# A change to a kernel

A Trainium2 kernel in raw Bass. Each change is traced through the code before it is run; then its result is given, and at the end why.

## The inputs

From the reference program:

~~~python
D_MODEL = 1024
BATCH = 1
SEQ = 256
DEPTH = 1
N_HEADS = 8
HEAD_DIM = 64
ATTN_WIDTH = N_HEADS * HEAD_DIM
KV_RANK = 128
IDX_HEADS = 8
IDX_DIM = 64
TOPK_MAX = 256
Q_BLOCK = 128
CHUNK = 128
GMLP_GROUPS = 4
GMLP_GROUP_DIM = 128
GMLP_WIDTH = GMLP_GROUPS * GMLP_GROUP_DIM
NUM_BUCKETS = 32
MAX_DISTANCE = 128
N_GROUPS = 4
EXPERTS_PER_GROUP = 8
N_EXPERTS = N_GROUPS * EXPERTS_PER_GROUP
TOP_K_INNER = 2
D_FF_EXPERT = 256
EPS = 1e-6
IN_SIZES = (ATTN_WIDTH, KV_RANK, IDX_HEADS * IDX_DIM, IDX_DIM, IDX_HEADS, GMLP_WIDTH, GMLP_WIDTH, D_MODEL, D_MODEL)
IN_COLS = ATTN_WIDTH + KV_RANK + IDX_HEADS * IDX_DIM + IDX_DIM + IDX_HEADS + 2 * GMLP_WIDTH + 2 * D_MODEL
DEPTH_2 = 2
D_RG = D_MODEL
RG_HEADS = 8
RG_HEAD_DIM = D_RG // RG_HEADS
D_ML = D_MODEL
ML_HEADS = 4
ML_HEAD_DIM = D_ML // ML_HEADS
D_MIX = D_RG + D_ML
D_IN = 2 * D_RG + 3 * D_ML
CONV_WIDTH = 4
RG_C = 8.0
ML_CHUNK = 128
_drawn_inputs = setup_inputs
def setup_inputs(seed=0):
    out = dict(first_inputs(seed))
    for name, value in second_inputs(seed + 1).items():
        if name != "x":
            out[name + "_2"] = value
    return out
def setup_inputs(seed=0):
    import zlib
    import numpy as np
    out = dict(_drawn_inputs(seed))
    spreads = {}
    factors = {'kv_norm_g': 4.859,
     'ln_v_g': 8.0,
     'ln_v_b': 8.0,
     'b_spatial': 8.0,
     'norm2_g': 3.461,
     'router_group_b': 3.947,
     'router_expert_b': 3.647,
     'final_norm_g': 5.505,
     'norm_g_2': 8.0,
     'rg_conv_b_2': 6.334,
     'rg_w_a_2': 3.06,
     'rg_b_a_2': 8.0,
     'rg_b_x_2': 8.0,
     'ml_conv_b_2': 8.0,
     'ml_w_if_2': 8.0,
     'ml_norm_g_2': 8.0,
     'final_g_2': 2.854}
    for name, (base, spread) in spreads.items():
        noise = np.random.default_rng([zlib.crc32(name.encode()), seed]).standard_normal(out[name].shape)
        drawn = base * np.exp(spread * noise) if base else spread * noise
        out[name] = __import__('jax').numpy.asarray(drawn.astype(out[name].dtype))
    for name, factor in factors.items():
        out[name] = (out[name] * factor).astype(out[name].dtype)
    return out
~~~

## The kernel

This version passes the check below. Parts that the changes do not touch are left out, as marked.

~~~python
from contextlib import ExitStack
import numpy as np
import concourse.bass as bass
from concourse import mybir
F32 = mybir.dt.float32
ALU = mybir.AluOpType
ACT = mybir.ActivationFunctionType
AX = mybir.AxisListType
P = 128
T = 256
TT = T // P
D = 1024
KB = D // P
# ... lines 14 to 19 left out
EXPERTS = EG * EPG
FF = 256
EPS = 1e-6
LAYERS = 2
# ... lines 24 to 28 left out
CW = 256
# ... lines 30 to 37 stand in the diff
    first = {"S": 0, "H": FIXED, "L": FIXED + HEAVY}[kind] + G * len([k for k, _, _ in UNITS if k == kind])
    UNITS.append((kind, len(LOAD_RANKS), G))
    LOAD_RANKS += range(first, first + G)
NU = len(UNITS)
# ... lines 42 to 46 left out
C_Q, C_CKV, C_QI, C_KI, C_WI, C_U, C_V, C_GA, C_GB = 0, 512, 640, 1152, 1216, 1224, 1736, 2248, 3272
# ... lines 48 to 56 stand in the diff
        self.banks, self.done, self.free = banks, done, free
        self.put, self.got, self.names = 0, 0, {}
    def acquire(self, pe, name=None):
        n = self.put
        self.put += 1
        self.names[name] = n + 1
        if n >= len(self.banks):
            pe.wait_ge(self.free, n + 1 - len(self.banks))
        return self.banks[n % len(self.banks)]
# ... lines 66 to 70 left out
    def upto(self, name):
        return self.names[name]
    def bank(self, n):
        return self.banks[(n - 1) % len(self.banks)]
class Chain:
    def __init__(self, eng, sem):
        self.eng, self.sem, self.count = eng, sem, {}
    def skip(self, sem, n):
        self.count[sem.name] = self.count.get(sem.name, 0) + n
    def __call__(self, ins, sem=None):
        sem = sem or self.sem
        n = self.count.get(sem.name, 0) + 1
        self.count[sem.name] = n
        ins.then_inc(sem, 1)
        self.eng.wait_ge(sem, n)
def build(nc, a, out):
    with ExitStack() as ctx:
        def sb(name, shape):
            return ctx.enter_context(nc.sbuf_tensor(name, shape, F32))
        def sem(name):
            return ctx.enter_context(nc.semaphore(name))
        psum = [ctx.enter_context(nc.psum_tensor(f"bank{i}", [P, 512], F32)) for i in range(8)]
        ring = [sb(f"ring{i}", [P, KB * CW]) for i in range(RING)]
# ... lines 94 to 97 left out
        mxp = sb("mxp", [P, KB * XW])
        s0, s1, s2, s3, s4 = (sb(f"s{i}", [P, MLH * 2 * VW]) for i in range(5))
        z0, z1, s5, s6, s7 = (sb(n, [P, 2048]) for n in ("z0", "z1", "s5", "s6", "s7"))
# ... lines 101 to 117 left out
        rt_b = sb("rt_b", [P, EG + EXPERTS])
# ... lines 119 to 124 stand in the diff
        n4 = sb("n4", [P, 2, KB])
        lam = sb("lam", [P, 5, LAYERS, KB])
# ... lines 127 to 130 left out
        comb = sb("comb", [P, TT, EXPERTS])
# ... lines 132 to 156 left out
        tga = z0[:, :].rearrange("p (b t) -> p b t", b=KB)
# ... lines 158 to 172 left out
        wsT = oth_t[:, 512:1024].rearrange("p (g j) -> p g j", g=GROUPS)
# ... lines 174 to 181 stand in the diff
        he = z0[:, 1024:1024 + FF]
        heTs = z0[:, 1024 + FF:1024 + 2 * FF].rearrange("p (b s) -> p b s", b=2)
# ... lines 184 to 190 left out
        hTd = tmp[:, :].rearrange("p (b t) -> p b t", b=KB)
# ... lines 192 to 195 left out
        kcp = mxp[:, 1600:1728].rearrange("p (n e) -> p n e", n=4)
# ... lines 197 to 201 left out
        upto = mxp[:, 352:352 + P]
        adasum = rxp[:, 896:896 + 3 * CW].rearrange("p (q c) -> p q c", q=3)
        key = mxp[:, 1832:1832 + TT * EXPERTS].rearrange("p (t e) -> p t e", t=TT)
# ... lines 205 to 237 left out
        A = Banks(psum[0:4], sem("a_done"), sem("a_free"))
        B = Banks(psum[4:8], sem("b_done"), sem("b_free"))
        C = Banks(psum[4:6], sem("c_done"), sem("c_free"))
        slot_full = [sem(f"slot_full{i}") for i in range(RING + 12)]
        chunk_used = sem("chunk_used")
        s_act, s_dve, s_pool = sem("act_step"), sem("dve_step"), sem("pool_step")
        S = {n: sem(n) for n in (
# ... lines 245 to 253 left out
            "norm2_loaded", "routed", "most_ready", "slots_ready", "gather_done", "gather_ready", "combT_done",
# ... lines 255 to 261 stand in the diff
        chunks = []
        def add(*parts):
            chunks.append(parts)
        full = lambda t: t[:, :].rearrange("p (k c) -> p k c", k=KB)
        def colpart(lo, n):
            return lambda t: full(t)[:, :, lo:lo + n]
# ... lines 268 to 274 stand in the diff
                ada_chunks.append(len(chunks))
                add((full, cols_of(a["w_ada_2"][l], j * CW)))
        for c in (C_Q, C_QI, C_U, C_V):
            for j in range(2):
                add((full, cols_of(w_in, c + j * CW)))
                add_ada()
# ... lines 281 to 312 stand in the diff
                addt((full, cols_of(wi2, 3 * D + j * CW)))
            for j in range(4):
# ... lines 315 to 320 stand in the diff
        slots_of = ring + [t[:, 0:KB * CW] for t in (s0, s1, s2, s3, s4, s5, vaug_t, s6, s7, oth_t)] + \
            [hT[:, :, :].rearrange("p b t -> p (b t)"), rxp[:, 0:KB * CW]]
        moe_slots = [RING + i for i in range(8)] + [(NB1 + i) % RING for i in range(RING)] + \
# ... lines 324 to 343 stand in the diff
            state = {"n": 0, "free": 0, "ada": 0}
            def chunk(k=None):
                n = state["n"]
                state["n"] += 1
                pe.wait_ge(slot_full[slot[n]], fill_value[n])
# ... lines 349 to 367 left out
            def used(pool=A, mm=None):
                if mm is None:
                    chunk_free.append((pool.done, pool.put))
                else:
# ... lines 372 to 391 stand in the diff
            tr(b[:, 0:25], rowsA[0:25, :], 25).then_inc(B.done, 1)
# ... lines 393 to 472 left out
            def gate_job():
# ... lines 474 to 477 left out
                    gst["w"] = chunk()
# ... lines 479 to 485 stand in the diff
                    o = (h % 2) * 64
# ... lines 487 to 525 left out
            for j in range(4):
                w = chunk()
                for m in range(2):
# ... lines 529 to 535 stand in the diff
                pe.wait_ge(C.free, C.upto(f"xo{j}{tiles[-1]}"))
                b = pool.acquire(pe, f"xT{j}{tiles[-1]}")
# ... lines 538 to 549 left out
            for j in range(4):
# ... lines 551 to 558 left out
                        turn_x(A, j - 1, (0, 1))
# ... lines 560 to 573 stand in the diff
            pe.matmul(b[:, EXPERTS:2 * EXPERTS], upto, member[:, 1, :], start=True, stop=False)
            pe.matmul(b[:, EXPERTS:2 * EXPERTS], allone[:, :], member[:, 0, :], start=False, stop=True) \
# ... lines 576 to 587 left out
            def loaded(j, c):
                n = expert_chunk[j, c]
                pe.wait_ge(slot_full[slot[n]], fill_value[n])
                return slots_of[slot[n]]
# ... lines 592 to 597 left out
            def reorder_out():
                pe.wait_ge(S["kcT_ready"], 1)
                for n in range(4):
                    mm = pe.matmul(psum[6][:, n * EXPERTS:(n + 1) * EXPERTS], kcT[:, n, :], place, start=True, stop=True)
                mm.then_inc(S["kcp_done"], 1)
            def gather(u):
# ... lines 604 to 607 left out
                for hf in range(2):
                    if u >= 2:
                        pe.wait_ge(S["down_out"], u * 8 + (2 * hf - 10))
# ... lines 611 to 625 left out
            def gate_up_own(u):
                _, j0, G = UNITS[u]
                SL = P // G
                for c, done in ((0, S["gate_done"]), (1, S["gu_done"])):
                    wt = [full(loaded(j0 + g, c)) for g in range(G)]
                    for kb in range(KB):
                        if c == 0 and kb % 4 == 0:
                            pe.wait_ge(S["gather_ready"], u * 2 + (1 + kb // 4))
                        for g in range(G):
                            part = slice(g * SL, (g + 1) * SL)
                            mm = pe.matmul(psum[3][part, c * FF:(c + 1) * FF], hgT[:, kb, part], wt[g][:, kb, :],
# ... lines 637 to 642 stand in the diff
                pe.wait_ge(S["heT_ready"], u + 1)
                wt = [loaded(j0 + g, 2)[:, :].rearrange("p (k c) -> p k c", k=2) for g in range(G)]
# ... lines 645 to 654 left out
            def turn(u):
                pe.wait_ge(S["he_ready"], u + 1)
# ... lines 657 to 659 left out
            def mix(u):
                pe.wait_ge(S["ye_ready"], u * 2 + 2)
                pe.wait_ge(S["combT_ready"], u + 1)
                for r in range(4):
                    if u >= 1:
                        pe.wait_ge(S["down_out"], u * 8 + (2 * r - 6))
# ... lines 666 to 691 stand in the diff
# ... lines 692 to 695 left out
# ... lines 696 to 703 stand in the diff
                    if u + 1 < NU:
# ... lines 705 to 707 left out
            with pe.Else():
# ... lines 709 to 712 left out
                for kb in range(KB):
                    for tt in range(TT):
                        mm = tr(psum[4 + kb // 2][:, (kb % 2) * T + tt * P:(kb % 2) * T + (tt + 1) * P],
# ... lines 716 to 723 stand in the diff
            assert len(chunk_free) == L0
            pe.wait_ge(S["down_out"], 4 * EXPERTS)
            for l in range(LAYERS):
# ... lines 727 to 732 left out
                for j in range(4):
                    w = chunk()
# ... lines 735 to 740 stand in the diff
                    b = A.acquire(pe, f"ri{l}{h}")
# ... lines 742 to 744 left out
                for name in ("rz", "mx"):
                    for j in range(4):
                        w = chunk()
# ... lines 748 to 753 stand in the diff
                        b = A.acquire(pe, f"mo{l}{j}{tt}")
                        for kb in range(KB):
                            mm = pe.matmul(b[:, 0:CW], hT[:, kb, tt * P:(tt + 1) * P], w[:, kb, :],
# ... lines 757 to 764 stand in the diff
                    for h in range(MLH):
                        b = A.acquire(pe, f"{name}{l}{h}")
# ... lines 767 to 770 left out
# ... lines 771 to 776 stand in the diff
                wv2 = full(chunk())
# ... lines 778 to 889 left out
        def _(sp):
# ... lines 891 to 903 left out
            def load(n, parts):
                i = slot[n]
                if i in last_on:
                    sp.wait_ge(*chunk_free[last_on[i]])
                last_on[i] = n
                for dst, src in parts:
                    sp.dma_start(dst(slots_of[i]), src).then_inc(slot_full[i], 16)
# ... lines 911 to 914 left out
            def expert_part(e, c):
                kind = ("w_gate", "w_up", "w_down")[c]
                k = 2 if c == 2 else KB
                return (lambda t: t[:, :].rearrange("p (k c) -> p k c", k=k),
                        a[kind][0, e].rearrange("(p k) c -> p k c", p=P))
# ... lines 920 to 924 left out
            ids = {}
            for n, (j, c) in enumerate(expert_order):
# ... lines 927 to 937 stand in the diff
                sp.wait_ge(S["layer_done"], LAYERS + tt + 1)
# ... lines 939 to 941 left out
        def _(act):
# ... lines 943 to 955 left out
# ... lines 956 to 968 stand in the diff
# ... lines 969 to 1012 left out
            gates = [(tga, m) for m in range(KB)] + [(tgb, m) for m in range(KB)]
            def gate_job():
# ... lines 1015 to 1022 stand in the diff
# ... lines 1023 to 1031 left out
                if h >= 1:
                    g = h - 1
                    o = (g % 2) * 64
                    b = A.take(act)
# ... lines 1036 to 1043 stand in the diff
                step(f(squares_r, x[:, tt, j * CW:(j + 1) * CW], ACT.Square,
                       accum_out=part_sq[:, 4 * tt + j:4 * tt + j + 1]), S["ssq_ready"])
            for j in range(4):
                if j >= 1:
# ... lines 1048 to 1063 stand in the diff
                step(f(xg[:, tt, :], xg[:, tt, :], ACT.Copy, scale=small[:, 2 + tt:3 + tt]), S["xg_scaled"])
# ... lines 1065 to 1068 left out
            def gathered(u):
                for hf in range(2):
                    act.wait_ge(S["gather_done"], u * 2 + (hf + 1))
# ... lines 1072 to 1074 left out
                f(combT[:, u % 2, :], psum[2][:, 0:T], ACT.Copy).then_inc(S["combT_ready"], 1)
            def unit(u):
                _, j0, G = UNITS[u]
                act.wait_ge(S["gu_done"], j0 + G)
                f(thgs, psum[3][:, 0:FF], ACT.Tanh, scale=0.5).then_inc(S["tanh_gate"], 1)
                act.wait_ge(S["heT_done"], u + 1)
                f(heTs, psum[3][:, 0:2 * P].rearrange("p (b s) -> p b s", b=2), ACT.Copy).then_inc(S["heT_ready"], 1)
                if u + 1 < NU:
                    gathered(u + 1)
                for hf in range(2):
                    if hf == 0:
                        act.wait_ge(S["down_half"], u + 1)
                    else:
                        act.wait_ge(S["down_done"], (j0 + G) * 4)
                    f(ye[:, hf * 512:(hf + 1) * 512], psum[5 + hf][:, :], ACT.Copy).then_inc(S["ye_ready"], 1)
            def gate_tanh(e):
                act.wait_ge(S["gu_done"], e + 1)
                if e >= 2:
                    act.wait_ge(S["he_ready"], e - 1)
                f(thg[:, e % 2, :], psum[e % 2][:, :], ACT.Tanh, scale=0.5).then_inc(S["tanh_gate"], 1)
# ... lines 1095 to 1104 left out
            act.wait_ge(S["down_out"], 4 * EXPERTS)
# ... lines 1106 to 1111 left out
            for l in range(LAYERS):
# ... lines 1113 to 1117 left out
                for hf in range(2):
# ... lines 1119 to 1124 stand in the diff
                        act.wait_ge(S["mod_ready"], l + 1)
# ... lines 1126 to 1131 left out
                def silu_part(dst, th_dst, name):
                    for m in range(KB):
# ... lines 1134 to 1144 stand in the diff
                    act.wait_ge(S["mconv_ready"], l * KB + m + 1)
                    step(f(mth[:, m, :], mc[:, m, :], ACT.Tanh, scale=0.5), S["mtanh_ready"])
# ... lines 1147 to 1158 stand in the diff
                           scale=0.5), A.free)
# ... lines 1160 to 1178 left out
                def z_job():
# ... lines 1180 to 1182 left out
                    if m >= 2:
                        act.wait_ge(S["zm_ready"], l * KB + m - 1)
# ... lines 1185 to 1224 left out
        def _(v):
# ... lines 1226 to 1311 left out
            for tt in range(TT):
# ... lines 1313 to 1315 left out
                ins = tten(gv[:, tt, :], gv[:, tt, :], lnb, ALU.add)
                step(ins, S["vln_ready"]) if tt == 1 else step(ins)
            v.wait_ge(S["mask_ready"], 2)
            for h in range(HEADS):
# ... lines 1320 to 1327 left out
                for tt in range(TT):
# ... lines 1329 to 1332 left out
                    step(tsc(pn, pn, rt[:, 4 + tt:5 + tt], None, ALU.mult), S["prob_ready"])
# ... lines 1334 to 1351 stand in the diff
            for m in range(KB):
                b = B.take(v)
                step(stt(mtmp[:, 0, :], tga[:, m, :], 1.0, b[:, 0:T], ALU.add, ALU.mult), B.free)
# ... lines 1355 to 1368 stand in the diff
            roots_n["ssq"] += 4 * TT
# ... lines 1370 to 1410 left out
                      ALU.mult), B.free)
# ... lines 1412 to 1432 stand in the diff
            def slots(u):
                picks(u)
                pick_weights(u)
# ... lines 1436 to 1458 left out
            step(tten(rt[:, 0:1], rt[:, 0:1], rt[:, 1:2], ALU.max))
            b = B.take(v)
            step(v.tensor_copy(order[:, :], b[0:1, 0:EXPERTS]), B.free)
            step(v.tensor_copy(most[:, :], rt[:, 0:1]), S["most_ready"])
            slots(1)
            v.wait_ge(S["kcT_done"], 1)
            step(v.tensor_copy(kcT, psum[5][0:EXPERTS, :].rearrange("p (n t) -> p n t", n=4)), S["kcT_ready"])
            v.wait_ge(S["kcp_done"], 1)
            step(v.tensor_copy(kcp, psum[6][:, 0:4 * EXPERTS].rearrange("p (n e) -> p n e", n=4)), S["kcp_ready"])
            fullest = v.value_load(most[0:1, 0:1], min_val=0, max_val=T)
            def act_own(u):
                v.wait_ge(S["tanh_gate"], u + 1)
                stt(sg, thgs, 1.0, psum[3][:, 0:FF], ALU.add, ALU.mult).then_inc(S["silu_ready"], 1)
                v.wait_ge(S["silu_ready"], u + 1)
                tten(he.rearrange("p (k m) -> p m k", k=2), psum[3][:, FF:2 * FF].rearrange("p (m k) -> p m k", k=2),
                     sg.rearrange("p (m k) -> p m k", k=2), ALU.mult).then_inc(S["he_ready"], 1)
                v.wait_ge(S["he_ready"], u + 1)
            def mix_add(u):
                for r in range(4):
                    v.wait_ge(S["mixed"], u * 4 + (r + 1))
                    if r == 0 and u > 0:
                        v.wait_ge(S["down_out"], u * 8)
# ... lines 1481 to 1491 stand in the diff
                for tt in range(TT):
                    for hf in range(2):
                        k = 2 * tt + hf
                        v.wait_ge(S["down_done"], e * 4 + (k + 1))
                        if k == 0 and e > 0:
                            v.wait_ge(S["down_out"], e * 4)
                        xs = x[:, tt, hf * 512:(hf + 1) * 512]
                        stt(xs, psum[4 + k][:, :], kcp[:, 2 + tt, e:e + 1], xs, ALU.mult, ALU.add) \
                            .then_inc(S["down_out"], 1)
# ... lines 1501 to 1508 left out
            with v.Else():
                v.wait_ge(S["xgT_done"], 1)
# ... lines 1511 to 1526 stand in the diff
                step(stt(gs[:, :], mod[:, KB:2 * KB], 1.0, colL[:, l, V_NORM:V_NORM + KB], ALU.add, ALU.mult))
# ... lines 1528 to 1539 left out
            for tt in range(TT):
                step(tsc(x[:, tt, :], xn[:, tt, :], small[:, 2 + tt:3 + tt], None, ALU.mult))
                ins = tsc(xn[:, tt, :], xn[:, tt, :], small[:, 2 + tt:3 + tt], small[:, 10 + tt:11 + tt],
# ... lines 1543 to 1667 left out
        def _(g):
# ... lines 1669 to 1722 left out
            g.wait_ge(S["ws_loaded"], 16)
            step(g.affine_select(out=wsn, in_=wsn, compare_op=ALU.is_ge, fill=0.0, base=0,
                                 pattern=[[0, GROUPS], [-1, P]], channel_multiplier=1), S["ws_masked"])
# ... lines 1726 to 1740 stand in the diff
# ... lines 1741 to 1752 left out
            for l in range(LAYERS):
                g.dma_start(wif[:, l, :, :], a["ml_w_if_2"][l].rearrange("(k p) g -> p k g", p=P)) \
                    .then_inc(S["gate_b_loaded"], 16)
                for k in range(2):
                    g.dma_start(bif[:, l, k:k + 1], a["ml_b_if_2"][l, k * MLH:(k + 1) * MLH].rearrange("(h o) -> h o", o=1)) \
# ... lines 1758 to 1764 stand in the diff
# ... lines 1765 to 1771 left out
# ... lines 1772 to 1777 stand in the diff
# ... lines 1778 to 1797 left out
~~~

## The check

Each version is built for the chip and then run in the instruction-level simulator with its race detector on. The run must end, and the outputs must be finite and agree with the reference within bounds. A version can fail by a data race, a semaphore race, a deadlock, NaN or inf, wrong values, a read of memory that it has not written, or a refusal by the build. The simulator fills memory that was never written with NaN and refuses most reads of bytes that still belong to an earlier tile.

## Change 1, to the kernel above

~~~diff
--- before.py
+++ after.py
@@ -30,8 +30,8 @@
 RING = 6
 SLOTS = 64
 PAIRS = EXPERTS // 2
-FIXED, HEAVY, LIGHT_SLOTS = 4, 4, 32
-SEQUENCE = "SSLHLLHLLL"
+FIXED, HEAVY, LIGHT_SLOTS = 6, 2, 32
+SEQUENCE = "SLSLSLHLLL"
 UNITS, LOAD_RANKS = [], []
 for kind in SEQUENCE:
     G = 4 if kind == "L" else 2
@@ -48,9 +48,8 @@
 V_NORM, V_ADA, V_RCW, V_MCW, V_RCB, V_BA, V_BX, V_LAM = 0, 8, 32, 64, 96, 104, 112, 120
 OUT_ORDER = ((0, 0), (0, 1), (1, 0), (1, 1), (0, 2), (1, 2), (0, 3), (1, 3))
 MIX_BANKS = (7, 4, 0, 1)
-ADA_CHUNKS = LAYERS * 3 * D // CW
+ADA_CHUNKS = 3 * D // CW
 ADA_LAG = 2
-ADA_POOL = 17
 LOG1P = [1.0 / k for k in (17, 15, 13, 11, 9, 7, 5, 3)]
 class Banks:
     def __init__(self, banks, done, free):
@@ -119,6 +118,7 @@
         wif = sb("wif", [P, LAYERS, 24, 8])
         bif = sb("bif", [MLH, LAYERS, 2])
         csil = sb("csil", [P, KB])
+        adasum1 = sb("adasum1", [P, 2, CW])
         adac = sb("adac", [P, LAYERS, 3 * KB])
         allone = sb("allone", [P, P])
         gs = sb("gs", [P, KB])
@@ -174,8 +174,8 @@
         bsp = rxp[0:1, 0:512]
         wi_w = mxp[:, 0:64].rearrange("p (k n) -> p k n", k=KB)
         rt_w = mxp[:, 64:64 + KB * (EG + EXPERTS)].rearrange("p (k n) -> p k n", k=KB)
-        heT = z0[:, 0:1024].rearrange("p (e b t) -> p e b t", e=2, b=2)
-        thg = z0[:, 1024:2048].rearrange("p (e n) -> p e n", e=2)
+        heT = z0[:, 0:2048].rearrange("p (e b t) -> p e b t", e=4, b=2)
+        thg = z1[:, 512:1536].rearrange("p (e n) -> p e n", e=2)
         sga = z1[:, 0:512]
         xg = xn
         hgT = z0[:, 0:KB * P].rearrange("p (b s) -> p b s", b=KB)
@@ -255,7 +255,7 @@
             "combT_ready", "ye_ready", "mixed", "heT_done", "heT_ready", "down_half",
             "rg_done", "place_ready", "kcT_done", "kcT_ready", "kcp_done",
             "kcp_ready", "ckv_ready", "xg_ready", "xT_ready", "router_done", "rstd_ready", "xg_raw", "xg_scaled",
-            "xgT_done", "xgT_ready", "ada_summed", "ada_summed_v", "zm_ready", "ident_ready", "ws_loaded")}
+            "xgT_done", "xgT_ready", "ada_summed", "zm_ready", "ident_ready", "ws_loaded")}
         def cols_of(w, c, n=CW):
             return w[:, c:c + n].rearrange("(k p) c -> p k c", p=P)
         w_in = a["w_in"][0]
@@ -268,7 +268,7 @@
         add((colpart(0, 128), cols_of(w_in, C_CKV, 128)), (colpart(128, 64), cols_of(w_in, C_KI, 64)),
             (colpart(192, 64), cols_of(w_in, C_KI, 64)))
         ada_chunks = []
-        ada_left = [(l, j) for l in range(LAYERS) for j in range(3 * D // CW)]
+        ada_left = [(l, j) for l in range(LAYERS) for j in range(ADA_CHUNKS)]
         def add_ada(n=1):
             for _ in range(n):
                 l, j = ada_left.pop(0)
@@ -281,32 +281,41 @@
         for c in (C_GA, C_GB):
             for j in range(4):
                 add((full, cols_of(w_in, c + j * CW)))
-                add_ada()
+                if c == C_GA:
+                    add_ada()
         for j in range(4):
             add((lambda t: full(t)[:, 0:4, :], cols_of(a["w_proj_a"][0], j * CW)),
                 (lambda t: full(t)[:, 4:8, :], cols_of(a["w_proj_b"][0], j * CW)))
-            add_ada()
         for j in range(4):
             add((full, cols_of(a["w_out"][0], j * CW)))
-            if j < 3:
-                add_ada(2 if j == 2 else 1)
-        assert not ada_left
+        assert len(ada_chunks) == ADA_CHUNKS
         first_expert_chunk = len(chunks)
         NB1 = first_expert_chunk
         tail = []
+        tail_ada = []
         def addt(*parts):
             tail.append(parts)
+        def addt_ada():
+            l, j = ada_left.pop(0)
+            tail_ada.append(len(tail))
+            addt((full, cols_of(a["w_ada_2"][l], j * CW)))
         for l in range(LAYERS):
             wi2 = a["w_in_2"][l]
             for j in range(4):
                 addt((full, cols_of(wi2, j * CW)))
+                if l == 0:
+                    addt_ada()
             addt((colpart(0, 128), a["rg_w_a_2"][l].rearrange("h d e -> d h e")),
                  (colpart(128, 128), a["rg_w_x_2"][l].rearrange("h d e -> d h e")))
             for c in (D, 2 * D):
                 for j in range(4):
                     addt((full, cols_of(wi2, c + j * CW)))
+                    if l == 0 and (c == D or j % 2):
+                        addt_ada()
             for j in range(2):
                 addt((full, cols_of(wi2, 3 * D + j * CW)))
+                if l == 0:
+                    addt_ada()
             for n in ("ml_w_q_2", "ml_w_k_2", "ml_w_v_2"):
                 addt((full, a[n][l].rearrange("h (k p) e -> p (h k) e", p=P)))
             for j in range(2, 4):
@@ -315,6 +324,7 @@
                 addt((full, cols_of(wi2, 4 * D + j * CW)))
             for kh, j in OUT_ORDER:
                 addt((full, cols_of(a["w_out_2"][l][kh * D:(kh + 1) * D, :], j * CW)))
+        assert not ada_left
         E0 = NB1
         L0 = NB1 + 3 * EXPERTS
         block = ctx.enter_context(nc.Block())
@@ -324,20 +334,23 @@
             [RING + 8 + i for i in range(4)]
         NM = len(moe_slots)
         nparts = [len(c) for c in chunks] + [1] * (3 * EXPERTS) + [len(c) for c in tail]
-        slot = [n % RING for n in range(NB1)] + [moe_slots[m % NM] for m in range(3 * EXPERTS)] + \
-            [(NB1 + t) % RING for t in range(len(tail))]
+        expert_use = [(j, c) for _, j0, G in UNITS for c in range(3) for j in range(j0, j0 + G)]
+        expert_order = [(j, c) for j, c in expert_use if LOAD_RANKS[j] < FIXED] + \
+            [(j, c) for j, c in expert_use if LOAD_RANKS[j] >= FIXED]
+        expert_chunk = {jc: E0 + m for m, jc in enumerate(expert_order)}
+        slot = [n % RING for n in range(NB1)] + moe_slots
+        for m in range(NM, 3 * EXPERTS):
+            before = expert_chunk[expert_use[m - NM]]
+            assert before < E0 + m
+            slot.append(slot[before])
+        slot += [(NB1 + t) % RING for t in range(len(tail))]
         fill_value, filled = [], [0] * len(slots_of)
         for n, k in enumerate(nparts):
             filled[slot[n]] += 16 * k
             fill_value.append(filled[slot[n]])
-        expert_chunk, expert_order = {}, []
-        for _, j0, G in UNITS:
-            for c in range(3):
-                for j in range(j0, j0 + G):
-                    expert_chunk[j, c] = E0 + len(expert_order)
-                    expert_order.append((j, c))
-        def ada_done(n):
-            return (S["ada_summed"], n + 1) if n < ADA_POOL else (S["ada_summed_v"], n + 1 - ADA_POOL)
+        ada_at = ada_chunks + [L0 + t for t in tail_ada]
+        def adasum_of(n):
+            return adasum[:, n % 3, :] if n < ADA_CHUNKS else adasum1[:, n % 2, :]
         chunk_free = []
         @block.tensor
         def _(pe):
@@ -372,20 +385,22 @@
                     state["free"] += 1
                     mm.then_inc(chunk_used, 1)
                     chunk_free.append((chunk_used, state["free"]))
-            def ada_job():
+            def ada_take():
+                chunk_free.append((S["ada_summed"], ada_at.index(state["n"]) + 1))
+                state["n"] += 1
+            def ada_sum():
                 n = state["ada"]
                 state["ada"] += 1
-                if n < ADA_CHUNKS:
-                    state["n"] += 1
-                    chunk_free.append(ada_done(n))
-                if n >= ADA_LAG:
-                    n -= ADA_LAG
-                    pe.wait_ge(*ada_done(n))
-                    b = A.acquire(pe, f"ada{n}")
-                    for m in range(2):
-                        mm = pe.matmul(b[:, m:m + 1], adasum[:, n % 3, m * P:(m + 1) * P], allone[:, 0:1],
-                                       start=True, stop=True)
-                    mm.then_inc(A.done, 1)
+                pe.wait_ge(S["ada_summed"], n + 1)
+                b = A.acquire(pe, f"ada{n}")
+                for m in range(2):
+                    mm = pe.matmul(b[:, m:m + 1], adasum_of(n)[:, m * P:(m + 1) * P], allone[:, 0:1],
+                                   start=True, stop=True)
+                mm.then_inc(A.done, 1)
+            def ada_job():
+                ada_take()
+                if ada_at.index(state["n"] - 1) % ADA_CHUNKS >= ADA_LAG:
+                    ada_sum()
             pe.wait_ge(S["ident_ready"], 1)
             pe.wait_ge(S["rows_loaded"], 16 * 4)
             b = B.acquire(pe, "colA")
@@ -479,7 +494,10 @@
                 projT(gst["w"], m, hT, A, f"g{2 * j + m}")
                 if m == 1:
                     used()
-                    ada_job()
+                    if j < 4:
+                        ada_job()
+                    elif j < 4 + ADA_LAG:
+                        ada_sum()
             for h in range(HEADS + 1):
                 gate_job()
                 if h < HEADS:
@@ -529,7 +547,6 @@
                     projT(w, m, oaT, B, f"ya{2 * j + m}", 4, 0)
                     projT(w, m, gmT, B, f"yb{2 * j + m}", 4, 4)
                 used(B)
-                ada_job()
             pe.wait_ge(S["mg_ready"], KB)
             NR = EG + EXPERTS
             def turn_x(pool, j, tiles):
@@ -560,14 +577,10 @@
                 used(C)
                 if j >= 1:
                     route(j - 1, (0, 1), (A.free, A.upto(f"xT{j - 1}1")))
-                for _ in range((1, 1, 2, 0)[j]):
-                    ada_job()
             turn_x(A, 3, (0,))
             turn_x(C, 3, (1,))
             route(3, (0,), (A.free, A.upto("xT30")))
             route(3, (1,), (C.free, C.upto("xT31")))
-            for _ in range(ADA_LAG):
-                ada_job()
             pe.wait_ge(S["routed"], 1)
             b = B.acquire(pe, "rank")
             pe.matmul(b[:, 0:EXPERTS], upto, member[:, 0, :], start=True, stop=True)
@@ -637,6 +650,8 @@
                                            start=(kb == 0), stop=(kb == KB - 1))
                             if kb == KB - 1:
                                 mm.then_inc(done, 1)
+                    if (u, c) == (0, 0):
+                        reorder_out()
             def down_own(u):
                 _, j0, G = UNITS[u]
                 SL = P // G
@@ -666,26 +681,28 @@
                     pe.matmul(psum[MIX_BANKS[r]][:, :], combT[:, u % 2, (r // 2) * P:(r // 2 + 1) * P],
                               ye[:, (r % 2) * 512:(r % 2 + 1) * 512], start=True, stop=True) \
                         .then_inc(S["mixed"], 1)
-            def pair_all(p):
-                for k, done in ((0, S["gate_done"]), (1, S["gu_done"])):
-                    for par in range(2):
-                        if p >= 1:
-                            pe.wait_ge(S["he_ready"], p * 2 + (par - 1))
-                        wt = full(loaded(p * 2 + par, k))
-                        for m in range(2):
-                            for kb in range(KB):
-                                mm = pe.matmul(psum[2 * k + par][:, m * T:(m + 1) * T], wt[:, kb, m:CW:2],
-                                               hTd[:, kb, :], start=(kb == 0), stop=(kb == KB - 1))
-                        mm.then_inc(done, 1)
-                for par in range(2):
-                    pe.wait_ge(S["he_ready"], p * 2 + (par + 1))
-                    if par == 1 or p >= 1:
-                        pe.wait_ge(S["down_out"], p * 8 + 4 * par)
-                    wt = loaded(p * 2 + par, 2)[:, :].rearrange("p (k c) -> p k c", k=2)
+            def unit_all(u):
+                _, j0, G = UNITS[u]
+                for e0 in range(j0, j0 + G, 2):
+                    for k, done in ((0, S["gate_done"]), (1, S["gu_done"])):
+                        for par in range(2):
+                            if e0 >= 2:
+                                pe.wait_ge(S["he_ready"], e0 + par - 1)
+                            wt = full(loaded(e0 + par, k))
+                            for m in range(2):
+                                for kb in range(KB):
+                                    mm = pe.matmul(psum[2 * k + par][:, m * T:(m + 1) * T], wt[:, kb, m:CW:2],
+                                                   hTd[:, kb, :], start=(kb == 0), stop=(kb == KB - 1))
+                            mm.then_inc(done, 1)
+                for e in range(j0, j0 + G):
+                    pe.wait_ge(S["he_ready"], e + 1)
+                    if e > 0:
+                        pe.wait_ge(S["down_out"], 4 * e)
+                    wt = loaded(e, 2)[:, :].rearrange("p (k c) -> p k c", k=2)
                     for tt in range(TT):
                         for hf in range(2):
                             for k in range(2):
-                                mm = pe.matmul(psum[4 + 2 * tt + hf][:, :], heT[:, par, k, tt * P:(tt + 1) * P],
+                                mm = pe.matmul(psum[4 + 2 * tt + hf][:, :], heT[:, e - j0, k, tt * P:(tt + 1) * P],
                                                wt[:, k, hf * 512:(hf + 1) * 512], start=(k == 0), stop=(k == 1))
                             mm.then_inc(S["down_done"], 1)
             pe.wait_ge(A.free, A.put)
@@ -696,8 +713,6 @@
             with pe.If(fullest < SLOTS + 1):
                 for u in range(NU):
                     gate_up_own(u)
-                    if u == 0:
-                        reorder_out()
                     if u >= 1:
                         mix(u - 1)
                     turn(u)
@@ -716,8 +731,8 @@
                                 xg[:, tt, kb * P:(kb + 1) * P])
                 mm.then_inc(S["xgT_done"], 1)
                 pe.wait_ge(S["xgT_ready"], 4)
-                for p in range(PAIRS):
-                    pair_all(p)
+                for u in range(NU):
+                    unit_all(u)
             for j, c in expert_order:
                 chunk_free.append((S[("gate_done", "gu_done", "down_done")[c]], (j + 1) * (4 if c == 2 else 1)))
             state["n"] = L0
@@ -735,6 +750,8 @@
                     for m in range(2):
                         projT(w, m, hT, A, f"rx{l}{2 * j + m}", tag=f"L{l}" if j == m == 0 else None)
                     used()
+                    if l == 0:
+                        ada_job()
                 w = full(chunk())
                 for h in range(KB):
                     pe.wait_ge(S["conv_ready"], l * KB + h + 1)
@@ -748,6 +765,8 @@
                         for m in range(2):
                             projT(w, m, hT, A, f"{name}{l}{2 * j + m}")
                         used()
+                        if l == 0 and (name == "rz" or j % 2):
+                            ada_job()
                 def out_gate(j):
                     w = full(chunk())
                     for tt in range(TT):
@@ -757,8 +776,10 @@
                                            start=(kb == 0), stop=(kb == KB - 1))
                         mm.then_inc(A.done, 1)
                     used()
-                out_gate(0)
-                out_gate(1)
+                for j in range(2):
+                    out_gate(j)
+                    if l == 0:
+                        ada_job()
                 wq = full(chunk())
                 pe.wait_ge(S["mc_ready"], l * KB + KB)
                 def headT(w, src, name):
@@ -771,6 +792,9 @@
                         mm.then_inc(A.done, 1)
                 headT(wq, lambda k: mc[:, k, :], "mq")
                 used()
+                if l == 0:
+                    for _ in range(ADA_LAG):
+                        ada_sum()
                 wk = full(chunk())
                 headT(wk, lambda k: mc[:, k, :], "mk")
                 used()
@@ -927,11 +951,11 @@
                 if n < NM:
                     for sem_value in overlaid.get(slot[E0 + n], ()):
                         sp.wait_ge(*sem_value)
-                if j >= FIXED and j not in ids:
+                if LOAD_RANKS[j] >= FIXED and j not in ids:
                     if not ids:
                         sp.wait_ge(B.free, B.upto("order"))
                     ids[j] = sp.value_load(order[0:1, j:j + 1], min_val=0, max_val=EXPERTS - 1)
-                load(E0 + n, [expert_part(ids.get(j, j), c)])
+                load(E0 + n, [expert_part(ids.get(j, LOAD_RANKS[j]), c)])
             for n, parts in enumerate(tail):
                 load(L0 + n, parts)
             for tt in range(TT):
@@ -956,13 +980,15 @@
             def out_copy(dst, n, func=ACT.Copy, **k):
                 b = A.take(act)
                 step(f(dst, b[:, 0:n], func, **k), A.free)
-            ada = {"n": 0}
+            ada = {"job": 0, "n": 0}
+            def ada_sum():
+                l, j = divmod(ada["n"], ADA_CHUNKS)
+                ada["n"] += 1
+                out_copy(adac[:, l, 2 * j:2 * j + 2], 2)
             def ada_job():
-                n = ada["n"] - ADA_LAG
-                ada["n"] += 1
-                if n >= 0:
-                    l, j = divmod(n, 3 * D // CW)
-                    out_copy(adac[:, l, 2 * j:2 * j + 2], 2)
+                ada["job"] += 1
+                if (ada["job"] - 1) % ADA_CHUNKS >= ADA_LAG:
+                    ada_sum()
             for dst, src in ((rowsA[0:8, :], r8(a["norm1_g"][0])), (rowsA[8:16, :], r8(a["norm2_g"][0])),
                              (rowsA[16:17, :], a["kv_norm_g"]), (rowsA[17:25, :], r8(a["c_2"][0]))):
                 act.dma_start(dst, src).then_inc(S["rows_loaded"], 16)
@@ -1015,8 +1041,10 @@
                 if gates:
                     t, m = gates.pop(0)
                     out_copy(t[:, m, :], T, ACT.Tanh, scale=0.5)
-                    if m % 2:
+                    if m % 2 and t is tga:
                         ada_job()
+                    elif m in (1, 3):
+                        ada_sum()
             for h in range(HEADS + 1):
                 gate_job()
                 if h < HEADS:
@@ -1036,8 +1064,6 @@
                     step(f(pT[:, g % 2, :, :], b[:, 0:384].rearrange("p (s q) -> p s q", s=3), ACT.Copy), A.free)
                     b = A.take(act)
                     step(f(oaT[o:o + 64, g // 2, :], b[o:o + 64, 0:T], ACT.Copy), A.free)
-            for _ in range(4):
-                ada_job()
             load_root_table()
             def part_squares(j, tt):
                 act.wait_ge(C.free, C.upto(f"xo{j}{tt}"))
@@ -1048,16 +1074,12 @@
                     for tt in range(TT):
                         part_squares(j - 1, tt)
                     out_copy(hT[:, 2 * j - 2:2 * j, :].rearrange("p b t -> p (b t)"), 2 * T)
-                for _ in range((1, 1, 2, 0)[j]):
-                    ada_job()
             part_squares(3, 0)
             b = A.take(act)
             step(f(hT[:, 6:8, 0:P], b[:, 0:T].rearrange("p (b t) -> p b t", b=2), ACT.Copy), A.free)
             part_squares(3, 1)
             roots(4, small[:, 2:4])
             step(f(small[:, 40:41], desc[:, 0:1], ACT.Exp))
-            for _ in range(ADA_LAG):
-                ada_job()
             act.wait_ge(S["rstd_ready"], 1)
             act.wait_ge(S["xg_raw"], 4 * TT)
             for tt in range(TT):
@@ -1119,6 +1141,8 @@
                     out_copy(gateB[:, hf * 512:(hf + 1) * 512], 512)
                 for m in range(KB):
                     out_copy(rxv[:, m, PAD:PAD + T], T)
+                    if l == 0 and m % 2:
+                        ada_job()
                 for h in range(KB):
                     b = A.take(act)
                     if h == 0:
@@ -1134,11 +1158,15 @@
                         b = A.take(act)
                         step(f(dst[:, m, :], b[:, 0:T], ACT.Copy))
                         step(f(th_dst[:, m, :], b[:, 0:T], ACT.Tanh, scale=0.5), A.free)
+                        if l == 0 and m % 2:
+                            ada_job()
                 act.wait_ge(S["xn_ready"], 2 + l)
                 act.wait_ge(B.free, B.upto(f"hTL{l}7"))
                 silu_part(zr, mth, "rz")
                 for m in range(KB):
                     out_copy(mxv[:, m, PAD:PAD + T], T)
+                    if l == 0 and m in (3, 7):
+                        ada_job()
                 act.wait_ge(S["rg_root_wanted"], l + 1)
                 step(f(tl[:, :, :], tl[:, :, :], ACT.Sqrt), S["rg_root"])
                 for m in range(KB):
@@ -1147,12 +1175,17 @@
                 def out_gate(j):
                     for tt in range(TT):
                         out_copy(oth[:, tt, j * CW:(j + 1) * CW], CW, ACT.Tanh, scale=0.5)
-                out_gate(0)
-                out_gate(1)
+                for j in range(2):
+                    out_gate(j)
+                    if l == 0:
+                        ada_job()
                 for h in range(MLH):
                     b = A.take(act)
                     step(f(mqT[:, 2 * h:2 * h + 2, :], b[:, :].rearrange("p (m t) -> p m t", m=2), ACT.Copy,
                            scale=0.5), A.free)
+                if l == 0:
+                    for _ in range(ADA_LAG):
+                        ada_sum()
                 for h in range(MLH):
                     b = A.take(act)
                     step(f(mkT[:, 2 * h:2 * h + 2, :], b[:, :].rearrange("p (m t) -> p m t", m=2), ACT.Copy,
@@ -1334,18 +1367,6 @@
             for g in range(GROUPS):
                 b = B.take(v)
                 step(tten(gmT[:, g, :], b[:, 0:T], guT[:, g, :], ALU.mult), B.free)
-            ada = {"n": ADA_POOL}
-            def ada_sums(count):
-                for n in range(ada["n"], ada["n"] + count):
-                    c = ada_chunks[n]
-                    v.wait_ge(slot_full[c % RING], fill_value[c])
-                    v.wait_ge(A.done, A.upto(f"ada{n - 3}"))
-                    w, dst = full(ring[c % RING]), adasum[:, n % 3, :]
-                    step(tsc(dst, w[:, 0, :], csil[:, 0:1], None, ALU.mult))
-                    for kb in range(1, KB):
-                        ins = stt(dst, w[:, kb, :], csil[:, kb:kb + 1], dst, ALU.mult, ALU.add)
-                        step(ins, S["ada_summed_v"]) if kb == KB - 1 else step(ins)
-                ada["n"] += count
             v.wait_ge(S["small_loaded"], 16 * 5)
             step(tten(rt_w, rt_w, colA[:, 8:16].unsqueeze(2).broadcast_to([P, KB, EG + EXPERTS]), ALU.mult))
             v.wait_ge(A.free, A.upto("g15"))
@@ -1355,14 +1376,11 @@
                 b = B.take(v)
                 step(stt(mtmp[:, 1, :], tgb[:, m, :], 1.0, b[:, 0:T], ALU.add, ALU.mult), B.free)
                 step(tten(mgT[:, m, :], mtmp[:, 0, :], mtmp[:, 1, :], ALU.add), S["mg_ready"])
-                if m % 2 and m > 1:
-                    ada_sums(1)
             for j in range(4):
                 for tt in range(TT):
                     b = C.take(v)
                     xs = x[:, tt, j * CW:(j + 1) * CW]
                     step(stt(xs, b[:, 0:CW], 0.5, xs, ALU.mult, ALU.add), C.free)
-                ada_sums((1, 1, 2, 0)[j])
             NR = EG + EXPERTS
             b = C.take(v)
             step(v.tensor_copy(hT[:, 6:8, P:T], b[:, 0:T].rearrange("p (b t) -> p b t", b=2)), C.free)
@@ -1412,21 +1430,21 @@
             def per_token(t, G):
                 return t.unsqueeze(2).broadcast_to([P, G, P // G])
             def picks(u):
-                _, j0, G = UNITS[u]
+                kind, j0, G = UNITS[u]
                 q = u % 2
                 if u >= 2:
                     v.wait_ge(S["combT_done"], u - 1)
                 numbers = slotno[:, 0:P // G].unsqueeze(1).broadcast_to([P, G, P // G])
                 for tt in range(TT):
-                    keys = key[:, tt, j0:j0 + G] if j0 < FIXED else kcp[:, tt, j0:j0 + G]
+                    keys = key[:, tt, LOAD_RANKS[j0]:LOAD_RANKS[j0] + G] if kind == "S" else kcp[:, tt, j0:j0 + G]
                     tten(pick[:, q, tt, :].rearrange("p (g s) -> p g s", g=G), numbers, per_token(keys, G),
                          ALU.is_equal).then_inc(S["slots_ready"], 1)
             def pick_weights(u):
-                _, j0, G = UNITS[u]
+                kind, j0, G = UNITS[u]
                 q = u % 2
                 v.wait_ge(S["slots_ready"], u * 4 + 2)
                 for tt in range(TT):
-                    weights = comb[:, tt, j0:j0 + G] if j0 < FIXED else kcp[:, 2 + tt, j0:j0 + G]
+                    weights = comb[:, tt, LOAD_RANKS[j0]:LOAD_RANKS[j0] + G] if kind == "S" else kcp[:, 2 + tt, j0:j0 + G]
                     tten(pickw[:, q, tt, :].rearrange("p (g s) -> p g s", g=G),
                          pick[:, q, tt, :].rearrange("p (g s) -> p g s", g=G), per_token(weights, G),
                          ALU.mult).then_inc(S["slots_ready"], 1)
@@ -1481,11 +1499,11 @@
                     xs = x[:, r // 2, (r % 2) * 512:(r % 2 + 1) * 512]
                     last = 4 * EXPERTS - 8 * NU if (u, r) == (NU - 1, 3) else 0
                     tten(xs, psum[MIX_BANKS[r]][:, :], xs, ALU.add).then_inc(S["down_out"], 2 + last)
-            def gu(e, par):
+            def gu(e, g, par):
                 v.wait_ge(S["tanh_gate"], e + 1)
                 stt(sga, thg[:, par, :], 1.0, psum[par][:, :], ALU.add, ALU.mult).then_inc(S["silu_ready"], 1)
                 v.wait_ge(S["silu_ready"], e + 1)
-                tten(heT[:, par, :, :], psum[2 + par][:, :].rearrange("p (b t) -> p b t", b=2),
+                tten(heT[:, g, :, :], psum[2 + par][:, :].rearrange("p (b t) -> p b t", b=2),
                      sga.rearrange("p (b t) -> p b t", b=2), ALU.mult).then_inc(S["he_ready"], 1)
                 v.wait_ge(S["he_ready"], e + 1)
             def down_add(e):
@@ -1511,16 +1529,15 @@
                 for n in range(4):
                     v.tensor_copy(hTd[:, 2 * n:2 * n + 2, :].rearrange("p b t -> p (b t)"), psum[4 + n][:, :]) \
                         .then_inc(S["xgT_ready"], 1)
-                for p in range(PAIRS):
-                    for par in range(2):
-                        gu(p * 2 + par, par)
-                    for par in range(2):
-                        down_add(p * 2 + par)
+                for _, j0, G in UNITS:
+                    for g in range(G):
+                        gu(j0 + g, g, g % 2)
+                    for g in range(G):
+                        down_add(j0 + g)
             v.wait_ge(S["down_out"], 4 * EXPERTS)
             def modulation(l):
                 mod = adac[:, l, :]
-                if l == 0:
-                    v.wait_ge(A.free, A.upto(f"ada{ADA_CHUNKS - 1}"))
+                v.wait_ge(A.free, A.upto(f"ada{(l + 1) * ADA_CHUNKS - 1}"))
                 step(tten(mod, mod, colL[:, l, V_ADA:V_ADA + 3 * KB], ALU.add))
                 step(tten(gdiag, ident[:, :].unsqueeze(1).broadcast_to([P, KB, P]),
                           mod[:, 2 * KB:3 * KB].unsqueeze(2).broadcast_to([P, KB, P]), ALU.mult), S["cbc_ready"])
@@ -1726,15 +1743,16 @@
             ada = {"n": 0}
             def ada_sums(count):
                 for n in range(ada["n"], ada["n"] + count):
-                    c = ada_chunks[n]
-                    g.wait_ge(slot_full[c % RING], fill_value[c])
-                    if n >= 3:
-                        g.wait_ge(A.done, A.upto(f"ada{n - 3}"))
-                    w = full(ring[c % RING])
+                    c = ada_at[n]
+                    g.wait_ge(slot_full[slot[c]], fill_value[c])
+                    back = 3 if n < ADA_CHUNKS else 2
+                    if n >= back and not ADA_CHUNKS <= n < ADA_CHUNKS + back:
+                        g.wait_ge(A.done, A.upto(f"ada{n - back}"))
+                    w = full(slots_of[slot[c]])
                     step(g.tensor_tensor(w, w, csil[:, :].unsqueeze(2).broadcast_to([P, KB, CW]), ALU.mult))
                     step(g.tensor_tensor(w[:, 0:4, :], w[:, 0:4, :], w[:, 4:8, :], ALU.add))
                     step(g.tensor_tensor(w[:, 0:2, :], w[:, 0:2, :], w[:, 2:4, :], ALU.add))
-                    step(g.tensor_tensor(adasum[:, n % 3, :], w[:, 0, :], w[:, 1, :], ALU.add), S["ada_summed"])
+                    step(g.tensor_tensor(adasum_of(n), w[:, 0, :], w[:, 1, :], ALU.add), S["ada_summed"])
                 ada["n"] += count
             g.wait_ge(S["csil_ready"], 1)
             ada_sums(4)
@@ -1758,7 +1776,7 @@
                         .then_inc(S["gate_b_loaded"], 16)
             g.wait_ge(S["vln_ready"], 1)
             g.dma_start(gfin[:, :], bcast(a["final_norm_g"], D)).then_inc(S["gfin_loaded"], 16)
-            ada_sums(ADA_POOL - ada["n"])
+            ada_sums(ADA_CHUNKS - ada["n"])
             g.wait_ge(S["norm2_loaded"], 16)
             for j in range(4):
                 ms = slice(j * (P // 4), (j + 1) * (P // 4))
@@ -1772,6 +1790,7 @@
             step(g.memset(rxv[:, :, 0:PAD], 0.0))
             step(g.memset(mxv[:, :, 0:PAD], 0.0))
             step(g.memset(vaug[:, :, :, MLD:VW], 1.0), S["pads_ready"])
+            ada_sums(ADA_CHUNKS)
             g.wait_ge(S["layer_done"], LAYERS)
             g.dma_start(gfin[:, :], bcast(a["final_g_2"], D)).then_inc(S["gfin_loaded"], 16)
 def bucket_of_distance():
~~~

### Trace

1. The hunks in order:
- FIXED/HEAVY become 6/2 and SEQUENCE becomes "SLSLSLHLLL".
- ADA_CHUNKS becomes 12 and ADA_POOL goes.
- `adasum1` [P, 2, 256] is new.
- `heT` grows to z0[0:2048], and `thg` moves to z1[512:1536].
- `ada_summed_v` is dropped.
- The ada chunks are split: layer 0 in the head, layer 1 in the tail.
- Slot assignment and `expert_order` are rebuilt, with fixed experts loaded first.
- PE gets `ada_take`/`ada_sum`; `reorder_out` moves into `gate_up_own`; `pair_all` becomes `unit_all`.
- SP uses `LOAD_RANKS[j]`.
- ACT's ada schedule changes.
- DVE loses its ada sums; `picks`, `pick_weights`, `gu` and the dense loop change.
- Pool takes all ada sums.

2. Unit table. S occurs three times with G=2 (6 experts), H once (2), L six times with G=4 (24), giving 32. LOAD_RANKS starts 0,1, 8..11, 2,3, 12..15, 4,5, 16..19, 6,7. Thus UNITS[0]=("S",0,2), UNITS[1]=("L",2,4), UNITS[2]=("S",6,2). Unit 1 was formerly ("S",2,2); it is now light.

3. Ada counts. The head holds 8 + 4 = 12 chunks, matching `assert len(ada_chunks) == ADA_CHUNKS`. The tail holds 4 + 4 (c == D) + 2 (odd j) + 2 = 12, so `assert not ada_left` holds.

4. Are PE and ACT in step on pool A? In the gates, PE runs `ada_job` for j<4 and `ada_sum` for j=4,5. ACT runs a job on odd m of `tga` and a sum at m=1,3 of `tgb`; these correspond. In the tail, rx has 4 jobs on each side, rz 4 and 4, mx 2 (PE odd j; ACT m in (3, 7)), out_gate 2, then ADA_LAG sums after "mq" on both. The sequences agree.

5. Buffers of the ada sums. For n=12,13 Pool writes fresh `adasum1` without a back wait; n=14 waits for `ada12` done before reusing index 0. Tail refills wait through `chunk_free.append((S["ada_summed"], ...))`, the last of Pool's steps on that ring buffer. `modulation(1)` waits for `ada23`. This closes.

6. Slots. `moe_slots` has 8+6+4=18 entries and the fixed chunks number 6*3=18. For m=18 the predecessor is expert_use[0] (order 0); m=24 takes use[6], order 18; m=36 takes use[18], order 6; m=54 takes use[36], order 12; m=60 takes use[42], order 42. Each is below m, so the assert holds, and each chunk has at most one successor.

Can unit 1 starve? Its up chunks at order 24,25 reuse the slots of order 18,19, freed at gate_done 3 and 4, which come in the c=0 pass. Its down chunks 26..29 wait on gate_done 5,6 and gu_done 3,4, all earlier on PE. No cycle appears, and in `unit_all` the same chunks free up in time: gates 2,3 and 4,5 precede the downs.

7. Dense path. `gu(j0 + g, g, g % 2)` fills heT[0..3]. The next unit overwrites heT only after the `down_add` calls of the unit, which wait down_done up to e*4+4 on the same DVE queue. PE's bank reuse at e0=4 waits he_ready 3 and 4. `thg` writes wait he_ready e-1, after its reader. sga z1[0:512] and thg z1[512:1536] are disjoint. Other tenants of z1 sit on left-out lines.

8. `picks` for unit 1. New code: `keys = key[...] if kind == "S" else kcp[:, tt, j0:j0 + G]`. With kind "L" and j0=2, `picks(1)` reads kcp[:, 0, 2:6] and kcp[:, 1, 2:6], and `pick_weights(1)` reads kcp[:, 2, 2:6] and kcp[:, 3, 2:6]. Who writes those bytes first? The printed DVE order, which no hunk touches (the hunks there cover 1412–1432 and resume at 1481), is:
`step(v.tensor_copy(most[:, :], rt[:, 0:1]), S["most_ready"])`
`slots(1)`
`v.wait_ge(S["kcT_done"], 1)`
`step(v.tensor_copy(kcT, ...), S["kcT_ready"])`
`v.wait_ge(S["kcp_done"], 1)`
`step(v.tensor_copy(kcp, psum[6]...), S["kcp_ready"])`.
So `slots(1)` issues both reads before the only printed writer of `kcp`. Previously unit 1 had j0=2 < FIXED=4 and read `key` and `comb`, already computed, so this order was harmless.

9. Could some wait inside `slots(1)` close this? `picks` waits on combT_done only for u >= 2; `pick_weights` waits on slots_ready 1*4+2=6, satisfied by the picks. Could another engine have filled kcp? Its content comes from psum[6], written by `reorder_out`, which waits `kcT_ready`; that is incremented by a DVE instruction after `slots(1)`. Hence the proper data cannot exist at that point on any schedule. Moving `reorder_out` earlier on PE does not reorder the DVE stream.

10. What do the bytes hold? `kcp` is mxp[:, 1600:1728]. Other printed views of mxp at this stage are 0:64, 64:352, 352:480 and 1832:1896, none of which covers that range. Layer code writes mxv only later. Some mxp views are on left-out lines, so an older tenant cannot be excluded; on the printed lines the bytes are unwritten and NaN-filled. If such a read were let through, the comparison with NaN would give 0, and `pickw` would take 0 times NaN, spreading NaN into combT and x. If an old tenant existed, unit 1 would gather wrong tokens, a wrong value instead.

11. Remaining places. SP loads fixed experts by `LOAD_RANKS[j]` (0..5), and `picks` indexes `key` and `comb` by the same number; these agree. `order[0:1, j]` and `place` are built on left-out lines, with position j as before. `reorder_out` after (u, c) = (0, 0) writes psum[6], whose down outputs come later on PE; DVE waits kcp_done before its If, and the sparse PE path supplies it without needing unit 1's pick. `adasum1` adds 2 KiB; the total cannot be formed.

12. Weighing. The fault of step 8 is certain by DVE program order, and precedes the If, so both branches execute it. It is expected first as a read of never-written bytes of `kcp`; NaN onward, or wrong values if an unseen tenant wrote them, are the secondary readings. The ada, slot and dense changes closed on their printed waits. The forecast is failure by that read.

Verdict before the run: it reads memory that it has not written, or goes out of bounds (chance of passing: 6 in 100).

### Result

The version read memory that it had not written, or went out of bounds.

~~~text
RuntimeError: Attempt to read data for sbuf tensor mxp (id: 16) accessed memory that's uninitialized
~~~

## Trying a fix

Step 8 found it: unit 1 is now "L", so `slots(1)` reads `kcp`, inside the named `mxp`, before its copy. SEQUENCE set it off. The repair must put both reads behind that copy; no other printed direct `slots` call is early.

~~~diff
--- before.py
+++ after.py
@@ -1479,9 +1479,9 @@
             step(v.tensor_copy(order[:, :], b[0:1, 0:EXPERTS]), B.free)
             step(v.tensor_copy(most[:, :], rt[:, 0:1]), S["most_ready"])
-            slots(1)
             v.wait_ge(S["kcT_done"], 1)
             step(v.tensor_copy(kcT, psum[5][0:EXPERTS, :].rearrange("p (n t) -> p n t", n=4)), S["kcT_ready"])
             v.wait_ge(S["kcp_done"], 1)
             step(v.tensor_copy(kcp, psum[6][:, 0:4 * EXPERTS].rearrange("p (n e) -> p n e", n=4)), S["kcp_ready"])
+            slots(1)
             fullest = v.value_load(most[0:1, 0:1], min_val=0, max_val=T)
             def act_own(u):
~~~

The copy's `step` waits for its own completion, so `kcp` is written before `picks(1)`. The counts of `slots_ready` stay. `kcp_done` now gates unit 1's picks, but `reorder_out` follows only unit 0's gate pass and the printed loop gathers the next unit after it, so no cycle is expected. The unseen gather waits and the unseen order and `place` lines could still hide a deadlock or wrong values; a pass is likelier. Chance of passing: 77 in 100.

The patched version passed the check.

The run confirms that, with the reads after the `kcp` copy, the version ends with outputs within bounds; it was not run on a chip. This cures the fault and keeps the change whole, giving up only the overlap of unit 1's picks with the `kcT_done` and `kcp_done` waits. The forecast says "the printed loop gathers the next unit after it", but only `if u + 1 < NU:` is printed; the gather is a guess at left-out lines.

## Why change 1 failed

The rule is that a write must come before the first read of its bytes; it comes from the check, which refuses most reads of memory never written, VectorE's read of `kcp` here among them. Before the change unit 1 was ("S", 2, 2), and `j0 < FIXED` (2 < 4) chose `key` and `comb`. A chip (not run) would be harmed too: by the code's order unit 1 would pick tokens and weights from stale bytes, and the sparse branch would use them.

The trace in hindsight. Steps 8 and 9 decided it and hold: one found the read ahead of the writer, the other found that no other engine could supply the data. Step 10 rested partly on left-out lines and could not exclude an older tenant of `mxp`; the message settles that the bytes read were unwritten. The patched version keeps the ada, slot and dense edits, though its run takes only one side of the If and so cannot support both the sparse and the dense path. The trace named no second fault.

To carry over. When a reordered work list changes the kind of an early unit and so the table it reads, compare the hard-coded early call, here `slots(1)`, with the place where that table is first written, here later on the same queue, even if no hunk touches that place.
